# A change to a kernel

A Trainium2 kernel in raw Bass. Each change is traced through the code before it is run; then its result is given, and at the end why.

## The inputs

From the reference program:

~~~python
D_MODEL = 1024
BATCH = 1
SEQ = 512
DEPTH = 1
RET_HEADS = 4
RET_DK = 128
RET_DV = 256
RET_CHUNK = 128
ROPE_BASE = 10000.0
ATT_PATTERNS = ((128, 1), (512, 4), (2048, 16))
ATT_GROUPS = 3
ATT_HEADS_PER_GROUP = 4
ATT_HEADS = ATT_GROUPS * ATT_HEADS_PER_GROUP
ATT_DH = 128
ATT_QBLOCK = 128
REL_BUCKETS = 32
REL_MAX_EXACT = REL_BUCKETS // 2
REL_MAX_DIST = 2048
N_EXPERTS = 32
TOP_K = 4
D_EXPERT = D_MODEL
SWIGLU_LIMIT = 7.0
SWIGLU_ALPHA = 1.702
MOE_BLOCK = 128
EPS = 1e-6
GN_EPS = 1e-5
RET_QK_W = RET_HEADS * RET_DK
RET_V_W = RET_HEADS * RET_DV
ATT_W = ATT_HEADS * ATT_DH
ATT_OUT_W = ATT_HEADS_PER_GROUP * ATT_DH
IN_SPLITS = (RET_QK_W, RET_QK_W, RET_V_W, RET_V_W, ATT_W, ATT_W, ATT_W, D_MODEL, D_MODEL)
IN_W = 9728
MIX_WIDTH = D_MODEL
DA_HEADS = 4
DA_QK_DIM = 64
DA_V_DIM = 2 * DA_QK_DIM
DA_WIDTH = DA_HEADS * DA_V_DIM
GLA_HEADS = 4
GLA_V_DIM = 64
GLA_K_DIM = GLA_V_DIM // 2
GLA_WIDTH = GLA_HEADS * GLA_V_DIM
GLA_GATE_RANK = 16
GLA_GATE_NORM = 16.0
def setup_inputs(seed=0):
    out = dict(first_inputs(seed))
    for name, value in second_inputs(seed + 1).items():
        if name != "x":
            out[name + "_2"] = value
    for name, value in third_inputs(seed + 2).items():
        if name != "x":
            out[name + "_3"] = value
    return out
def setup_inputs(seed=0):
    import zlib
    import numpy as np
    out = dict(_drawn_inputs(seed))
    spreads = {}
    factors = {'b_mlp1': 5.074,
     'b_mlp2': 5.02,
     'rwkv_k_k_3': 6.966,
     'rwkv_ln_w_3': 8.0,
     'rwkv_ln_b_3': 8.0,
     'norm_final_3': 2.692}
    for name, (base, spread) in spreads.items():
        noise = np.random.default_rng([zlib.crc32(name.encode()), seed]).standard_normal(out[name].shape)
        drawn = base * np.exp(spread * noise) if base else spread * noise
        out[name] = jnp.asarray(drawn.astype(out[name].dtype))
    for name, factor in factors.items():
        out[name] = (out[name] * factor).astype(out[name].dtype)
    return out
~~~

## The kernel

This version passes the check below. Parts that the changes do not touch are left out, as marked.

~~~python
import math
from contextlib import ExitStack, contextmanager
from dataclasses import dataclass
from typing import Callable
import numpy as np
import concourse.bass as bass
from concourse import mybir
F32 = mybir.dt.float32
F32R = mybir.dt.float32r
I32 = mybir.dt.int32
ALU = mybir.AluOpType
ACT = mybir.ActivationFunctionType
AX = mybir.AxisListType.X
P = 128
D = 1024
S = 512
NT = S // P
KD = D // P
# ... lines 19 to 26 left out
SPILLS = S * TOPK // CAP - 1
FFN = 2816
FFN_T = FFN // P
RWKV_C = 32
SPLIT = ("ret", "gate_a", "ret_o", "att", "gate_b", "w_o", "b2_qkv", "b2_rest", "b2_out", "b2_up", "b2_down",
# ... lines 32 to 34 left out
        self.chunks, self.stages, self.span, self.slot_loads, self.landed_at = [], [], {}, [0] * RING, []
    def add(self, stage, chunk):
        n = len(self.chunks)
        first, _ = self.span.get(stage, (n, n))
        self.span[stage] = (first, n + 1)
# ... lines 40 to 45 left out
    parts, at = [], 0
# ... lines 47 to 52 left out
def rows(w, k0, nk, c0, n=512):
    return [(n, 0, n, w[k0 * P:(k0 + nk) * P, c0:c0 + n].rearrange("(k p) n -> p k n", p=P))]
class Kit:
    def __init__(self, nc, ctx, A, out, stream):
        self.nc, self.ctx, self.A, self.out, self.stream, self.scoped = nc, ctx, A, out, stream, []
# ... lines 58 to 60 left out
        self.hT = self.sb(ctx, "hT", [P, KD, S])
        self.ident = self.sb(ctx, "identity", [P, P])
        self.ones = self.sb(ctx, "ones", [P, P])
        self.ps = ctx.enter_context(nc.psum_tensor("psum", [P, 8, 512], F32))
        self.landed = [self.sem(f"slot{i}_landed") for i in range(RING)]
        self.w = self.sb(ctx, "split_w", [P, 2, 2, HALF], F32R)
        self.rounded, self.split, self.first_used = self.sem("rounded"), self.sem("split"), self.sem("first_used")
        split = [n for n, stage in enumerate(stream.stages) if stage in SPLIT]
        self.split_no = {n: i for i, n in enumerate(split)}
# ... lines 70 to 72 left out
        self.act_evac, self.act_evac_n = self.sem("act_evac"), 0
# ... lines 74 to 76 left out
        self.loads, self.loads_n = self.sem("loads"), 0
# ... lines 78 to 81 left out
    def joined(self):
        with self.nc.Block() as self.block:
            yield
        self.block = None
# ... lines 86 to 92 left out
    def sb(self, ctx, name, shape, dt=F32):
        return ctx.enter_context(self.nc.sbuf_tensor(name, shape, dt))
    def gap(self, ctx, name, nbytes, side="left"):
        ctx.enter_context(self.nc.sbuf_tensor(f"{name}_gap", [P, nbytes // 4], F32, side=side))
    def sem(self, name):
        sem = self.ctx.enter_context(self.nc.semaphore(name))
        self.scoped.append(sem)
        return sem
# ... lines 101 to 133 left out
    def issue(self, sp, n):
        for width, at, cols, src in self.stream.chunks[n]:
            nk = src.shape[1]
            dst = self.ring[:, n % RING, 0:nk * width].rearrange("p (k n) -> p k n", n=width)
            sp.dma_start(dst[:, :, at:at + cols], src).then_inc(self.landed[n % RING], 16)
    def refill(self, sp, first, last):
        for n in range(first, last):
            if n + RING < len(self.stream.chunks):
                sp.wait_ge(self.chunk_used, n + 1)
                self.issue(sp, n + RING)
    def idle(self, count, out):
        n = out.shape[-1]
        for _ in range(count):
            self.nc.tensor.matmul(out, self.w[:, 1, 0, 0:P], self.w[:, 1, 1, 0:n], start=True, stop=True)
    def wait_chunk(self, pe, n):
        pe.wait_ge(self.landed[n % RING], self.stream.landed_at[n])
    def use_T(self, pe, n, width, tile, src, out, last, m=P, sub=slice(None), nk=KD):
        w = self.slot(n, width)
        for k in range(nk):
            ins = self.nc.tensor.matmul(out, w[:, k, tile * P:tile * P + m], src[:, k, sub], start=(k == 0),
                                        stop=(k == nk - 1))
        if last:
            ins.then_inc(self.chunk_used, 1)
        return ins
def linear(K, stage, kind, src, per_unit, act=None, dve=None, act_runs_ahead=2):
# ... lines 159 to 165 left out
    act0, dve0 = K.act_evac_n, K.dve_evac_n
# ... lines 167 to 225 left out
        self.K, self.nc = K, K.nc
# ... lines 227 to 243 left out
        r0, nr, _ = self.halves_of(n)[place]
# ... lines 245 to 247 left out
        raw, high, _ = self.views(n, place)
# ... lines 249 to 261 left out
class Onward(SplitAhead):
    def __init__(self, K, stage, kind, pair, norm):
        self.first, self.kind, self.pair, self.norm = K.stream.span[stage][0], kind, pair, norm
        super().__init__(K, None)
        K.split_whole.add(self.first)
        K.multiplied.add((self.first, 0))
    def high(self, sc):
        self.make_high(sc, self.first, 1)
    def low(self, po, rows):
        if rows:
            po.wait_ge(self.norm.high, rows)
        self.make_low(po, self.first, 1)
    def products(self, pe):
        K, nc = self.K, self.nc
        n, lowered = self.first, self.norm.lowered
        _, nr, _ = self.halves_of(n)[0]
        pe.wait_ge(K.split, self.number(n, 0))
        w = K.w[:, 0, :, :].rearrange("p s (k n) -> p s k n", n=K.stream.chunks[n][0][0])
        if self.kind == "T":
            for k in range(nr):
                pe.wait_ge(lowered, max(2, k + 1))
                for tile in range(2):
                    for a, b in ((0, 0), (1, 0), (0, 1)):
                        ins = nc.tensor.matmul(K.ps[:, tile, :], w[:, a, k, tile * P:(tile + 1) * P],
                                               self.pair[:, b, k, :], start=(k + a + b == 0), stop=False)
        else:
            for t in range(NT):
                pe.wait_ge(lowered, max(t + 1, nr))
                for k in range(nr):
                    for a, b in ((0, 0), (1, 0), (0, 1)):
                        ins = nc.tensor.matmul(K.ps[:, t, :], self.pair[:, a, k, t * P:(t + 1) * P], w[:, b, k, :],
                                               start=(k + a + b == 0), stop=False)
        ins.then_inc(K.first_used, 1)
class Forward(SplitAhead):
    def __init__(self, K, stage, pair):
        self.first, self.pair = K.stream.span[stage][0], pair
# ... lines 298 to 305 left out
        K, n = self.K, self.first
        r0, nr, _ = self.halves_of(n)[place]
# ... lines 308 to 338 left out
        K, n, x = self.K, self.first, self.part_of(0)
# ... lines 340 to 349 left out
    def __init__(self, K, stage, last=None):
# ... lines 351 to 377 left out
    def rows(self, out, x, w, r0, nr, opens, closes):
        for k in range(nr):
            for a, b in ((0, 0), (1, 0), (0, 1)):
                ins = self.nc.tensor.matmul(out, x(a, r0 + k), w[:, b, k, :],
                                            start=(opens and r0 + k + a + b == 0),
                                            stop=(closes and r0 + k == KD - 1 and b == 1))
        return ins
    def tiles(self, pe, n, pair, out, count=2):
        nk = self.K.stream.chunks[n][0][3].shape[1]
        for r0, nr, place in self.halves[n]:
# ... lines 388 to 421 left out
def linear_split(K, stage, kind, src, per_unit, act=None, dve=None, act_runs_ahead=2, paired=True, tiles=None,
                 after=None, guests=(), lead=None, parts=None, hold=False, loads=None, onward=None,
                 source=None, aside=None, asked=False, vacated=None, entry=None, made=None):
# ... lines 425 to 432 left out
    act0, dve0 = K.act_evac_n, K.dve_evac_n
# ... lines 434 to 437 left out
        W = SplitWeights(K, stage)
# ... lines 439 to 604 left out
        def scalar(sc, follow=None):
# ... lines 606 to 617 left out
        def vector(ve, follow=None):
# ... lines 619 to 659 left out
    def __init__(self, K, name, vectors, ctx, cols=None):
        self.K, self.vectors, self.at, r = K, vectors, {}, 0
# ... lines 662 to 666 left out
        self.cols = K.sb(ctx, name, [P, r]) if cols is None else cols
        self.raw = K.sb(ctx, f"{name}_rows", [P, P])
        self.loaded, self.turned, self.copied = (K.sem(f"{name}_{s}") for s in ("loaded", "turned", "copied"))
# ... lines 670 to 674 left out
        K, r = self.K, self.n
# ... lines 676 to 681 left out
    def __init__(self, K, name, ctx, scale, shift, dst=None, pair=None, xn=None, junk=None):
        self.K, self.nc, self.scale, self.shift, self.dst, self.pair = K, K.nc, scale, shift, dst, pair
        self.name, n_ = name, lambda s: K.sem(f"{name}_{s}")
        self.x_ready, self.squared, self.summed, self.var, self.root = (
            n_(s) for s in ("x_ready", "squared", "summed", "var", "root"))
        self.inverted, self.normed, self.turned, self.high = (n_(s) for s in ("inverted", "normed", "turned", "high"))
        self.by_act, self.by_dve, self.lowered = n_("by_act"), n_("by_dve"), n_("lowered")
# ... lines 689 to 691 left out
        self.ss = K.sb(ctx, f"{name}_ss", [P, 2, NT])
# ... lines 693 to 705 left out
        nc, ss, x = self.nc, self.ss, self.K.x
# ... lines 707 to 727 left out
        nc, ss = self.nc, self.ss
# ... lines 729 to 772 left out
        nc, ss = self.nc, self.ss
# ... lines 774 to 791 left out
        bias = self.shift[:, k:k + 1] if self.shift is not None else 0.0
# ... lines 793 to 836 left out
        self.K, self.nc, self.c, self.bias_cols, self.bias = K, K.nc, c_cols, bias_cols, bias
# ... lines 838 to 840 left out
        self.sig_done, self.cs_done, self.evac, self.loaded = n_("sig"), n_("cs"), n_("evac"), n_("loaded")
        self.copied, self.summed, self.mods_ready = n_("copied"), n_("summed"), n_("mods_ready")
# ... lines 843 to 847 left out
        self.cols = K.sb(ctx, f"{stage}_cols", [P, 6, KD])
# ... lines 849 to 861 left out
        K, nc = self.K, self.nc
# ... lines 863 to 875 left out
        K, ahead = self.K, len(self.part_banks)
# ... lines 877 to 899 left out
        K, nc, out, s = self.K, self.nc, self.total(i), self.sections[i]
# ... lines 901 to 913 left out
        bias = lambda sec: self.bias_cols[:, KD * (2 * i + sec % 3):KD * (2 * i + sec % 3) + KD]
# ... lines 915 to 984 left out
        self.K, self.nc, self.gain = K, K.nc, gain
        n_ = lambda s: K.sem(f"{name}_{s}")
        self.x_ready, self.squared, self.summed, self.var, self.root = (
            n_(s) for s in ("x_ready", "squared", "summed", "var", "root"))
        self.inverted, self.done, self.loaded = n_("inverted"), n_("done"), n_("loaded")
        self.junk, self.gb = room[:, 0:2, :], room[:, 2:4, :].rearrange("p a n -> p (a n)")
        self.ss = K.sb(ctx, f"{name}_ss", [P, NT, 2])
# ... lines 992 to 1004 left out
        cols = slice(half * 512, half * 512 + 512)
# ... lines 1006 to 1018 left out
        ss = self.ss
# ... lines 1020 to 1031 left out
        self.K, self.nc, self.bias, self.lam, self.M, self.C3 = K, K.nc, bias, lam, M, C3
        self.r, self.gain, self.junk = r, gain, junk
        n_ = lambda s: K.sem(f"turnover_{s}")
        self.loaded, self.squared, self.scaled, self.summed, self.root, self.inverted, self.left = (
            n_(s) for s in ("loaded", "squared", "scaled", "summed", "root", "inverted", "left"))
# ... lines 1037 to 1043 left out
        K, nc = self.K, self.nc
# ... lines 1045 to 1062 left out
        K, nc, sums = self.K, self.nc, self.sums
# ... lines 1064 to 1085 left out
def enter_turned(K, dst, pair, asked):
    with ExitStack() as ctx:
        N = Norm(K, "b2_norm", ctx, K.mods3[:, 0, :], None, dst, pair, K.x)
        onward = Onward(K, "b2_qkv", "N", pair, N)
        with K.stage() as block:
            @block.sync
            def _(sp):
                for one in asked:
                    one.sp(sp)
            @block.gpsimd
            def _(po):
                onward.low(po, 0)
            @block.scalar
            def _(sc):
                N.act_evac(sc)
                onward.high(sc)
            @block.vector
            def _(ve):
                N.dve_evac(ve)
            @block.tensor
# ... lines 1106 to 1111 stand in the diff
    tiles, after = K.sem(f"{stage}_tiles"), norm or final
    gated = K.sem(f"{stage}_gated")
    if norm:
        norm.by_tile(gate is not None)
    def dve(j, banks, wait_tile):
        for t in range(NT):
            wait_tile(t)
            x = K.x[:, t, j * 512:(j + 1) * 512]
            if gate is not None:
                nc.vector.tensor_tensor(banks[:, t, :], banks[:, t, :], gate[:, j * 512:(j + 1) * 512], ALU.mult)\
                    .then_inc(gated, 1)
                nc.vector.wait_ge(gated, NT * j + t + 1)
            ins = nc.vector.tensor_tensor(x, banks[:, t, :], x, ALU.add)
            if after:
                ins.then_inc(after.x_ready, 1)
            if norm and j:
                norm.dve_tile(nc.vector, t)
    linear_split(K, stage, "N", src, per_unit, dve=dve, paired=False, tiles=tiles, after=after,
                 guests=guests, lead=lead, parts=parts, loads=loads, onward=onward, source=source, asked=asked,
                 vacated=vacated, entry=entry, made=made)
RH, RDK, RDV = 4, 128, 256
AH, AG = 4, 3
# ... lines 1134 to 1171 left out
    first, _ = K.stream.span["ret"]
# ... lines 1173 to 1181 left out
        raw, qk, t1 = K.hT[:, 0:2, :], K.hT[:, 2:4, :], K.hT[:, 4:6, :]
        y = K.hT[:, 6:8, :].rearrange("p a (t n) -> p (a t) n", n=RDV)
        W, onward = SplitWeights(K, "ret"), Forward(K, "gate_a", pair)
        v = K.sb(ctx, "ret_v", [P, NT, RDV])
        sg = spare[:, RH + 2:RH + 4, :].rearrange("p a (t n) -> p (a t) n", n=RDV)
# ... lines 1187 to 1191 left out
        bias = BiasTables(K, name, ctx, rel, hot, jobs, AG * AH, 2,
                          [K.hT[:, a:a + 3, :].rearrange("p a n -> p (a n)") for a in (5, 2)])
# ... lines 1194 to 1346 left out
    def vacated(pe, j):
        if j == 1:
            pe.wait_ge(low_done, RH)
# ... lines 1350 to 1923 left out
    def split(self, part, eng, u, js, ahead):
        for j in js:
            if j < PER:
                part(eng, u, j)
            elif ahead:
                part(eng, u + 1, j - PER)
# ... lines 1930 to 2342 left out
def block1(K):
    nc, A = K.nc, K.A
    with ExitStack() as ctx:
# ... lines 2346 to 2354 left out
        with nc.sbuf_tensor("b1_merged", [P, KD, S], F32) as merged:
# ... lines 2356 to 2358 left out
            with ExitStack() as mid:
# ... lines 2360 to 2379 left out
                with nc.sbuf_tensor("b1_attT", [P, AH, S], F32) as attT:
# ... lines 2381 to 2387 left out
                    with nc.sbuf_tensor("b1_gate_b", [P, KD, S], F32) as gb:
# ... lines 2389 to 2397 left out
            K.mods3 = K.later_ctx.enter_context(nc.sbuf_tensor("b3_mods", [P, 4, KD], F32, side="right"))
# ... lines 2399 to 2406 left out
        with ExitStack() as mctx:
# ... lines 2408 to 2410 left out
            rows = [nc.dram_tensor(f"moe_{s}_rows", (ROWS, D), F32, kind="Internal").ap() for s in ("h", "y")]
# ... lines 2412 to 2457 left out
DH, DQK, DV = 4, 64, 128
GH, GDK, GDV, GC = 4, 32, 64, 64
# ... lines 2460 to 2509 left out
def turn_tiles(K, name, sources, dests, scale=None):
    nc = K.nc
    turned, copied = K.sem(f"{name}_turned"), K.sem(f"{name}_copied")
    with K.stage() as block:
        @block.tensor
        def _(pe):
            for i, src in enumerate(sources):
                if i >= 8:
                    pe.wait_ge(copied, i - 7)
                for t in range(NT):
                    ins = nc.tensor.transpose(K.ps[:, i % 8, t * P:(t + 1) * P], src(t), K.ident[:, :])
                ins.then_inc(turned, 1)
        @block.scalar
        def _(sc):
            for i, dst in enumerate(dests):
                sc.wait_ge(turned, i + 1)
# ... lines 2526 to 2535 stand in the diff
    with ExitStack() as ctx:
        s = K.sb(ctx, f"{name}_s", [P, 2, 2, S])
        w = K.sb(ctx, f"{name}_w", [P, 2, S])
        pT = K.sb(ctx, f"{name}_pTs", [P, S])
# ... lines 2540 to 2543 left out
        section = lambda u: u - BEGIN if 0 <= u - BEGIN < 12 else None
        with K.stage() as block:
            @block.sync
            def _(sp):
                G.sp(sp)
                K.refill(sp, mod_first, mod_last)
            @block.gpsimd
            def _(po):
                ahead.low_ahead(po)
            @block.tensor
            def _(pe):
                def score(u):
                    h, i = u // NT, u % NT
                    if u >= 2:
                        pe.wait_ge(biased, u - 1)
                    for m in range(2):
                        r = slice(m * DQK, (m + 1) * DQK)
# ... lines 2561 to 2566 stand in the diff
                for u in range(U):
                    h, i = u // NT, u % NT
                    if u:
                        pe.wait_ge(pT_ready, u)
                    if u < 2 or u >= U - 2:
                        K.idle(6, ps[:, 4, 0:384])
                    pe.wait_ge(mixed, u + 1)
# ... lines 2574 to 2581 left out
                    pe.wait_ge(pT_ready, u + 1)
                    if u:
                        pe.wait_ge(stored, u)
# ... lines 2585 to 2592 left out
            def _(sc):
                def soften(u):
                    b, n = u % 2, (u % NT + 1) * P
                    sc.wait_ge(maxed, u + 1)
                    for m in range(2):
                        nc.scalar.activation(s[:, b, m, 0:n], s[:, b, m, 0:n], ACT.Exp, bias=nm[:, b, m:m + 1],
                                             scale=1.0, accum_out=l[:, b, m:m + 1]).then_inc(softmax, 1)
                soften(0)
                soften(1)
                for u in range(U):
# ... lines 2603 to 2605 left out
                    if u:
                        sc.wait_ge(av, u)
                    nc.scalar.activation(pT[:, 0:n], ps[:, 4, 0:n], ACT.Copy).then_inc(pT_ready, 1)
# ... lines 2609 to 2612 left out
                    sc.wait_ge(av, u + 1)
# ... lines 2614 to 2620 stand in the diff
                def soften(u):
                    h, i = u // NT, u % NT
                    n, b = (i + 1) * P, u % 2
                    ve.wait_ge(scores, u + 1)
                    if u >= 2:
                        ve.wait_ge(mixed, u - 1)
                    nc.vector.tensor_tensor(s[:, b, :, 0:n], ps[:, 2 * b:2 * b + 2, 0:n],
                                            TB[:, h, (3 - i) * P:].unsqueeze(1).to_broadcast([P, 2, n]), ALU.add)\
                        .then_inc(biased, 1)
# ... lines 2630 to 2635 stand in the diff
                    n, b = (u % NT + 1) * P, u % 2
                    ve.wait_ge(softmax, 2 * u + 2)
                    K.dve_link(nc.vector.reciprocal(l[:, b, :], l[:, b, :]))
                    K.dve_link(nc.vector.tensor_tensor(l[:, b, 1:2], l[:, b, 1:2], neg_lam, ALU.mult))
# ... lines 2640 to 2642 left out
                    nc.vector.scalar_tensor_tensor(w[:, b, 0:n], s[:, b, 1, 0:n], l[:, b, 1:2], w[:, b, 0:n],
                                                   ALU.mult, ALU.add).then_inc(mixed, 1)
                    if u + 2 < U:
                        soften(u + 2)
                    if u and section(u - 1) is not None:
# ... lines 2648 to 2653 stand in the diff
        sb = lambda name, shape: ctx.enter_context(K.nc.sbuf_tensor(f"tail_{name}", shape, F32, side="right"))
# ... lines 2655 to 2658 left out
        self.gn, self.sg = sb("gn", [P, 1]), sb("sg", [P, 1])
# ... lines 2660 to 2671 left out
def rest_projections(K, pair, rest, glrT, qk, qkT, gq, r, bias):
    nc, ps = K.nc, K.ps
    first, last = K.stream.span["b2_rest"]
    lr, end = K.stream.span["b2_lr"]
    var, root, squared, normed, turned, copied, lr_copied, row_done, row_copied = (
        K.sem(f"rest_{n}") for n in "var root squared normed turned copied lr row rowcopied".split())
    act0, groups = K.act_evac_n, 2 * NT * 8
    with ExitStack() as ctx:
        W = SplitWeights(K, "b2_rest")
        ms, sd = K.sb(ctx, "rest_ms", [P, groups]), K.sb(ctx, "rest_sd", [P, groups])
# ... lines 2682 to 2688 stand in the diff
                bias.sp_spread(sp)
# ... lines 2690 to 2692 left out
            def _(po):
# ... lines 2694 to 2717 stand in the diff
                        pe.wait_ge(K.act_evac, act0 + 4)
                    if i == 7:
                        pe.wait_ge(lr_copied, 1)
                    for t in range(NT):
                        ins = nc.tensor.transpose(ps[:, turn_bank[i], t * P:(t + 1) * P],
                                                  qk[:, i // DH, t, (i % DH) * P:(i % DH + 1) * P], K.ident[:, :])
                    ins.then_inc(turned, 1)
            @block.scalar
            def _(sc):
                def evacuate(j):
                    sc.wait_ge(K.chunk_used, first + j + 1)
                    if j == 3:
                        sc.wait_ge(squared, 1)
# ... lines 2731 to 2737 stand in the diff
                    W.act_high(sc, first + j, 0)
# ... lines 2739 to 2745 left out
                for i in range(2 * DH):
                    sc.wait_ge(turned, i + 1)
                    nc.scalar.activation(qkT[:, i // DH, i % DH, :], ps[:, turn_bank[i], :], ACT.Identity,
                                         scale=gq if i < DH else 1.0, bias=0.0).then_inc(copied, 1)
# ... lines 2750 to 2756 stand in the diff
                    ins = nc.vector.tensor_reduce(ms[:, 8 * i:8 * i + 8], sq, AX, ALU.add)
                    if i < 2 * NT - 1:
                        K.dve_link(ins)
                ins.then_inc(squared, 1)
                ve.wait_ge(squared, 1)
# ... lines 2762 to 2764 left out
                nc.vector.tensor_tensor(view, view, ms[:, :].unsqueeze(2).to_broadcast([P, groups, DQK]), ALU.mult)\
# ... lines 2766 to 2774 stand in the diff
    kv_done, kv_used, state_ready, o_done = (K.sem(f"gla_{n}") for n in "kv kv_used state o".split())
    pooled, pool_copied, pool_mixed, pool_out = (K.sem(f"pool_{n}") for n in "pooled copied mixed out".split())
# ... lines 2777 to 2782 stand in the diff
    flat = lambda a: a[:, :, :].rearrange("p t n -> p (t n)")
    with ExitStack() as ctx:
        z, az, la, el = (qk[:, 1, t, :].rearrange("p (t n) -> p t n", n=W) for t in range(NT))
        eb, en = K.sb(ctx, "gla_eb", [P, NT, W]), K.sb(ctx, "gla_en", [P, NT, W])
        qT, kT = K.sb(ctx, "gla_qT", [P, S]), K.sb(ctx, "gla_kT", [P, S])
        at = K.sb(ctx, "gla_at", [P, NT, GH, P])
# ... lines 2789 to 2792 left out
        pT = K.sb(ctx, "pool_T", [P, 2, S])
# ... lines 2794 to 2799 left out
        with K.stage() as block:
            @block.tensor
            def _(pe):
                pe.wait_ge(K.loads, K.loads_n)
                for t in range(NT):
# ... lines 2805 to 2810 stand in the diff
                        out = ps[r, 6 + g // 2, i * P:(i + 1) * P]
                        ins = nc.tensor.matmul(out, u[:, i, g * 64:(g + 1) * 64], G.band[:, g, 0 if i == 0 else 1, :],
                                               start=True, stop=(i == 0))
                        if i:
                            ins = nc.tensor.matmul(out, u[:, i - 1, g * 64:(g + 1) * 64], G.band[:, g, 2, :],
# ... lines 2816 to 2885 left out
                K.idle(14, ps[:, 0, 0:384])
                for half in range(2):
                    pe.wait_ge(g_normed, half + 1)
                    for i in range(2):
                        for t in (2 * half, 2 * half + 1):
                            ins = nc.tensor.transpose(ps[:, i, t * P:(t + 1) * P], b_out[:, t, i * P:(i + 1) * P],
                                                      K.ident[:, :])
                        if half:
                            ins.then_inc(g_turned, 1)
                K.idle(8, ps[:, 2, 0:384])
            @block.scalar
            def _(sc):
                sc.wait_ge(absd, 1)
                nc.scalar.activation(flat(az), flat(az), ACT.Exp, scale=-1.0).then_inc(ln_in, 1)
# ... lines 2900 to 2902 left out
                nc.scalar.activation(pT[:, :, :], ps[:, 6:8, :], ACT.Copy).then_inc(pool_copied, 1)
                sc.wait_ge(cum, 1)
                nc.scalar.activation(flat(eb), ps[:, 1, :], ACT.Exp).then_inc(expd, 1)
                nc.scalar.activation(flat(en), ps[:, 1, :], ACT.Exp, scale=-1.0).then_inc(expd, 1)
# ... lines 2907 to 2911 left out
                for i in range(2):
                    nc.scalar.activation(mixedT[:, 6 + i, :], ps[:, 6 + i, :], ACT.Identity, scale=pool_scale[:, i:i + 1],
                                         bias=0.0).then_inc(pool_out, 1)
                sc.wait_ge(turned, 1)
                nc.scalar.activation(qT[:, :], ps[:, 4, :], ACT.Copy)
                nc.scalar.activation(kT[:, :], ps[:, 5, :], ACT.Copy).then_inc(qkT_ready, 1)
# ... lines 2918 to 2924 stand in the diff
                    if half:
                        sc.wait_ge(g_gated, 1)
                    nc.scalar.activation(sq_half(half), ps[:, 2 + half, :], ACT.Square).then_inc(g_squared, 1)
# ... lines 2928 to 2936 stand in the diff
                K.dve_link(nc.vector.tensor_scalar(G.sg[:, :], G.sg[:, :], 1.0 - LAM_INIT, None, ALU.mult))
                nc.vector.tensor_tensor(G.tri[:, 2, :], G.tri[:, 1, :], G.tri[:, 0, :], ALU.subtract)\
                    .then_inc(after_ready, 1)
                ve.wait_ge(zdone, 1)
                K.dve_link(nc.vector.tensor_tensor(z, ps[:, 0, :].rearrange("p (t n) -> p t n", n=W),
                                                   G.gb[:, :].unsqueeze(1).to_broadcast([P, NT, W]), ALU.add))
# ... lines 2943 to 2993 left out
                for half in range(2):
                    part = by_head(rows_of(b_out, half))
# ... lines 2996 to 3003 stand in the diff
        return nc.scalar.activation(sg[:, j % 2, :, :], banks[:, 0:2, :], ACT.Sigmoid)
# ... lines 3005 to 3011 stand in the diff
    def __init__(self, K, ctx):
# ... lines 3013 to 3017 left out
        right = lambda name, shape: ctx.enter_context(K.nc.sbuf_tensor(f"b3_{name}", shape, F32, side="right"))
        cols = right("cols", [P, sum(v.shape[0] for _, v in vectors) // P])
# ... lines 3020 to 3024 left out
def block2(K):
    nc, A = K.nc, K.A
    with ExitStack() as ctx:
        K.later = Later(K, K.later_ctx)
        C = Columns(K, "b2_cols", [("g1", A["attn_norm_g_2"][0]), ("g2", A["ffn_norm_g_2"][0]),
# ... lines 3030 to 3033 left out
        with ExitStack() as mix:
            qk = K.sb(mix, "b2_qk", [P, 2, NT, 512])
            v = K.sb(mix, "b2_v", [P, NT, 512])
            rest = K.sb(mix, "b2_rest", [P, 4, NT, 256])
            glrT = K.sb(mix, "b2_glrT", [16, S])
            ss = K.sb(mix, "b2_ss", [P, NT, DH])
            right = mix.enter_context(ExitStack())
            da = mix.enter_context(ExitStack())
            TB = K.sb(da, "b2_TB", [P, DH, S])
            lam = Lambda(K, da)
# ... lines 3044 to 3047 left out
            with ExitStack() as heads:
# ... lines 3049 to 3051 left out
                bias = BiasTables(K, "b2_bias", heads, A["rel_bias_2"], A["k_hot2"],
                                  [(h, 0, 640, 1, 127, TB[:, h, :]) for h in range(DH)], DH, 4,
# ... lines 3054 to 3086 stand in the diff
C3_MQ, C3_MK, C3_MV = 2564, 2820, 3076
RW_T = 4
RW_H = 8
CT = P // RWKV_C
DECAY_SCALE = -math.exp(-0.5)
GN_EPS_3 = 64e-5
LEVELS = (2, 4, 8, 16)
# ... lines 3094 to 3106 left out
class Prepare:
    def __init__(self, K, ctx, keep, feat, col):
# ... lines 3109 to 3120 left out
        right = lambda name, shape: keep.enter_context(K.nc.sbuf_tensor(f"b3_{name}", shape, F32, side="right"))
# ... lines 3122 to 3371 left out
                def idle(count):
                    for _ in range(count):
                        nc.tensor.matmul(ps[:, 7, 128:512], K.w[:, 0, 0, 0:P], K.w[:, 0, 1, 0:384], start=True, stop=True)
# ... lines 3375 to 3788 left out
def rwkv_finish(K, y, ya, R, col, out, source, taps, left):
# ... lines 3790 to 3799 left out
    with ExitStack() as ctx:
# ... lines 3801 to 3806 left out
        with K.stage() as block:
# ... lines 3808 to 3879 left out
            def _(ve):
# ... lines 3881 to 3889 left out
                def normalise(h):
                    ve.wait_ge(root, h + 1)
                    K.dve_link(nc.vector.reciprocal(ms[:, h, :], sd[:, h, :]))
                    nc.vector.tensor_tensor(part(y, h), part(y, h), spread(ms, h), ALU.mult).then_inc(normed, 1)
# ... lines 3894 to 3908 left out
                        .then_inc(finished, 1)
# ... lines 3910 to 3916 stand in the diff
    copied, conv, sig, made = (K.sem(f"cu_{n}") for n in "copied conv sig made".split())
    u = K.sb(ctx, "cu_u", [P, 2, 4, S + 2])
    c, sg = K.hT[:, 0:4, :], K.hT[:, 4:6, :]
    W = SplitWeights(K, stage)
# ... lines 3921 to 3926 stand in the diff
            b = 4 * (j % 2)
# ... lines 3928 to 3985 left out
def block3(K):
    nc, A = K.nc, K.A
    with ExitStack() as ctx:
        gates, mods, col = K.later.gates, K.later.mods, K.later.col
        ya, ffn = K.sb(ctx, "b3_ya", [P, NT, 512]), ctx.enter_context(ExitStack())
        with ExitStack() as mix:
            early = mix.enter_context(ExitStack())
            feat = K.sb(early, "b3_feat", [P, 14, S])
            with ExitStack() as att:
# ... lines 3995 to 3999 left out
                with K.pair_ctx:
# ... lines 4001 to 4005 left out
                    shifted_features(K, pair, feat, col("mu", 14), F,
                                     lambda pe, j: pe.wait_ge(K.act_evac, act0 + 5 + j // 2))
# ... lines 4008 to 4016 left out
            taps = (Columns(K, "b3_cw01", [("0", A["conv_w_3"][0, 0]), ("1", A["conv_w_3"][0, 1])], ffn),
                    Columns(K, "b3_cw2b", [("2", A["conv_w_3"][0, 2]), ("b", A["conv_b_3"][0])], ffn))
            finished = rwkv_finish(K, y, ya, R, col, K.hT, source, taps, left)
        with ffn:
            with ExitStack() as leave:
                norm = Norm(K, "b3_norm2", leave, mods[:, 2, :], mods[:, 3, :], K.hT, pair)
                add_residual(K, "b3_out", K.hT, 2, gate=gates[:, 0, :], norm=norm, guests=taps, asked=True,
# ... lines 4024 to 4035 stand in the diff
    large = exact + (np.log(d / np.float32(exact)) / np.float32(math.log(max_dist / exact)) * np.float32(16))\
# ... lines 4037 to 4143 left out
~~~

## The check

Each version is built for the chip and then run in the instruction-level simulator with its race detector on. The run must end, and the outputs must be finite and agree with the reference within bounds. A version can fail by a data race, a semaphore race, a deadlock, NaN or inf, wrong values, a read of memory that it has not written, or a refusal by the build. The simulator fills memory that was never written with NaN and refuses most reads of bytes that still belong to an earlier tile.

## Change 1, to the kernel above

~~~diff
--- before.py
+++ after.py
@@ -1106,6 +1106,7 @@
             def _(pe):
                 pe.nop().then_inc(N.turned, KD)
                 onward.products(pe)
+    return N.lowered
 def add_residual(K, stage, src, per_unit, gate=None, norm=None, final=None, guests=(), lead=None, parts=None, loads=None,
                  onward=None, source=None, asked=False, vacated=None, entry=None, made=None):
     nc = K.nc
@@ -2526,10 +2527,10 @@
                 s = scale(i) if scale else None
                 nc.scalar.activation(dst, K.ps[:, i % 8, :], ACT.Identity, scale=s if s is not None else 1.0, bias=0.0)\
                     .then_inc(copied, 1)
-def diff_attention(K, name, qT, kT, v, TB, neg_lam, a_out, ss, M, G):
+def diff_attention(K, name, qT, kT, v, TB, neg_lam, a_out, ss, M, G, heads_turned, tables):
     nc, ps = K.nc, K.ps
-    scores, biased, maxed, softmax, mixed, turned, pT_ready, av, stored = (
-        K.sem(f"{name}_{n}") for n in "scores biased maxed softmax mixed turned pT av stored".split())
+    scores, biased, maxed, softmax, mixed, turned, pT_ready, av, stored, squared = (
+        K.sem(f"{name}_{n}") for n in "scores biased maxed softmax mixed turned pT av stored squared".split())
     U, BEGIN = DH * NT, 1
     mod_first, mod_last = K.stream.span["mod3"]
     ahead = SplitAhead(K, mod_last)
@@ -2561,6 +2562,7 @@
                         ins = nc.tensor.matmul(ps[:, 2 * (u % 2) + m, 0:(i + 1) * P], qT[r, h, i * P:(i + 1) * P],
                                                kT[r, h, 0:(i + 1) * P], start=True, stop=True)
                     ins.then_inc(scores, 1)
+                pe.wait_ge(heads_turned, 2 * DH)
                 score(0)
                 score(1)
                 M.pe_begin(pe)
@@ -2614,7 +2616,7 @@
                     nc.scalar.activation(a_out[:, i, h * DV:(h + 1) * DV], av_out(u), ACT.Copy).then_inc(stored, 1)
                     sc.wait_ge(stored, u + 1)
                     nc.scalar.activation(junk[:, :], a_out[:, i, h * DV:(h + 1) * DV], ACT.Square,
-                                         accum_out=ss[:, i, h:h + 1])
+                                         accum_out=ss[:, i, h:h + 1]).then_inc(squared, 1)
                 ahead.high_ahead(sc)
             @block.vector
             def _(ve):
@@ -2630,6 +2632,7 @@
                     ve.wait_ge(biased, u + 1)
                     K.dve_link(nc.vector.tensor_reduce(nm[:, b, :], s[:, b, :, 0:n], AX, ALU.max))
                     nc.vector.tensor_scalar(nm[:, b, :], nm[:, b, :], -1.0, None, ALU.mult).then_inc(maxed, 1)
+                ve.wait_ge(tables.spread, 16 * len(tables.jobs))
                 soften(0)
                 soften(1)
                 for u in range(U):
@@ -2648,6 +2651,7 @@
                         M.dve_section(ve, section(u - 1))
                 for i in range(2):
                     M.dve_mods(ve, i)
+    return stored, squared
 class TailConstants:
     def __init__(self, K, ctx):
         self.K = K
@@ -2682,7 +2686,8 @@
         r16 = K.sb(ctx, "rest_r16", [16, S])
         sq = rest[:, 3, 0:2, :].rearrange("p t (g d) -> p (t g) d", d=DQK)
         view = qk[:, :, :, :].rearrange("p a t (g d) -> p (a t g) d", d=DQK)
-        turn_bank = (1, 2, 3, 4, 5, 6, 7, 0)
+        turn_bank = (5, 6, 7, 0, 1, 2, 3, 4)
+        bank_of = lambda j: 4 * ((j + 1) % 2)
         with K.stage() as block:
             @block.sync
             def _(sp):
@@ -2694,24 +2699,23 @@
                 W.pool(po)
             @block.tensor
             def _(pe):
-                for t in range(NT):
-                    ins = nc.tensor.matmul(ps[0:16, 4, t * P:(t + 1) * P], r[:, 1, t:t + 1].to_broadcast([P, 16]),
-                                           K.ident[:, :], start=True, stop=True)
-                ins.then_inc(row_done, 1)
                 for j in range(4):
+                    pe.wait_ge(K.act_evac, act0 + j - 1)
                     if j == 1:
+                        for t in range(NT):
+                            ins = nc.tensor.matmul(ps[0:16, 0, t * P:(t + 1) * P], r[:, 1, t:t + 1].to_broadcast([P, 16]),
+                                                   K.ident[:, :], start=True, stop=True)
+                        ins.then_inc(row_done, 1)
                         pe.wait_ge(row_copied, 1)
-                    if j >= 2:
-                        pe.wait_ge(K.act_evac, act0 + j - 1)
                     for r0, nr, place in W.halves[first + j]:
                         w = W.ready(pe, first + j, place)
                         for t in range(NT):
-                            ins = W.rows(ps[:, 4 * (j % 2) + t, 0:256], lambda a, k: pair[:, a, k, t * P:(t + 1) * P], w,
+                            ins = W.rows(ps[:, bank_of(j) + t, 0:256], lambda a, k: pair[:, a, k, t * P:(t + 1) * P], w,
                                          r0, nr, True, True)
                         W.used(ins, place)
                 K.wait_chunk(pe, lr)
                 pe.wait_ge(K.act_evac, act0 + 3)
-                K.use_T(pe, lr, 16, 0, K.hT, ps[0:16, 0, :], True, m=16)
+                K.use_T(pe, lr, 16, 0, K.hT, ps[0:16, 4, :], True, m=16)
                 pe.wait_ge(normed, 1)
                 for i in range(2 * DH):
                     if i == 3:
@@ -2731,7 +2735,7 @@
                     if j == 1:
                         sc.wait_ge(bias.stored, 16)
                     for t in range(NT):
-                        ins = nc.scalar.activation(rest[:, j, t, :], ps[:, 4 * (j % 2) + t, 0:256], ACT.Copy,
+                        ins = nc.scalar.activation(rest[:, j, t, :], ps[:, bank_of(j) + t, 0:256], ACT.Copy,
                                                    scale=r[:, 1, t:t + 1])
                     ins.then_inc(K.act_evac, 1)
                 for j in range(4):
@@ -2750,7 +2754,7 @@
             @block.vector
             def _(ve):
                 ve.wait_ge(row_done, 1)
-                nc.vector.tensor_copy(r16[:, :], ps[0:16, 4, :]).then_inc(row_copied, 1)
+                nc.vector.tensor_copy(r16[:, :], ps[0:16, 0, :]).then_inc(row_copied, 1)
                 for i in range(2 * NT):
                     part = view[:, 8 * i:8 * i + 8, :]
                     K.dve_link(nc.vector.tensor_tensor(sq, part, part, ALU.mult))
@@ -2766,9 +2770,10 @@
                     .then_inc(normed, 1)
                 ve.wait_ge(K.chunk_used, lr + 1)
                 ve.wait_ge(row_copied, 1)
-                nc.vector.tensor_tensor(glrT[:, :], ps[0:16, 0, :], r16[:, :], ALU.mult).then_inc(lr_copied, 1)
+                nc.vector.tensor_tensor(glrT[:, :], ps[0:16, 4, :], r16[:, :], ALU.mult).then_inc(lr_copied, 1)
     K.act_evac_n += 4
-def mixture_tail(K, G, glrT, qk, rest, ss, pool_scale, mixedT):
+    return copied
+def mixture_tail(K, G, glrT, qk, rest, ss, pool_scale, mixedT, M, stored, squared):
     nc, ps = K.nc, K.ps
     zdone, absd, ln_in, lndone, la_ready, cum, after_ready, expd, decd, qk_ready, turned, qkT_ready, scored, masked = (
         K.sem(f"gla_{n}") for n in "z abs ln_in ln la cum after exp dec qk turned qkT scored masked".split())
@@ -2777,6 +2782,7 @@
     a_var, a_root, a_normed, a_turned = (K.sem(f"subln_{n}") for n in "var root normed turned".split())
     gated, g_var, g_root, g_normed, g_turned = (K.sem(f"glan_{n}") for n in "gated var root normed turned".split())
     g_gated, g_squared = K.sem("glan_gateddone"), K.sem("glan_squared")
+    rows_done, last_row = K.sem("tail_rows"), K.sem("tail_last_row")
     W = GH * GDK
     a_out = qk[:, 0, :, :]
     gqk, gv, gr, u = (rest[:, i, :, :] for i in range(4))
@@ -2805,6 +2811,8 @@
                     ins = nc.tensor.matmul(ps[:, 0, t * W:(t + 1) * W], glrT[:, t * P:(t + 1) * P], G.gw[:, :],
                                            start=True, stop=True)
                 ins.then_inc(zdone, 1)
+                pe.wait_ge(M.evac, 12)
+                pe.wait_ge(stored, DH * NT)
                 for g in range(4):
                     r = slice((g % 2) * 64, (g % 2) * 64 + 64)
                     for i in range(NT):
@@ -2918,7 +2926,8 @@
                 nc.scalar.activation(flat(gate), flat(gr), ACT.Sigmoid).then_inc(gated, 1)
                 for i in range(DH):
                     sc.wait_ge(a_turned, i + 1)
-                    nc.scalar.activation(mixedT[:, i, :], ps[:, 4 + i, :], ACT.Identity, scale=G.sg[:, :], bias=0.0)
+                    nc.scalar.activation(mixedT[:, i, :], ps[:, 4 + i, :], ACT.Identity, scale=G.sg[:, :], bias=0.0)\
+                        .then_inc(rows_done, 1)
                 K.act_root_table(gsd)
                 for half in range(2):
                     sc.wait_ge(o_done, half + 1)
@@ -2928,9 +2937,10 @@
                 sc.wait_ge(g_var, 1)
                 nc.scalar.activation(gsd[:, :], gms[:, :], ACT.Sqrt).then_inc(g_root, 1)
                 sc.wait_ge(g_turned, 1)
-                nc.scalar.activation(mixedT[:, 4, :], ps[:, 0, :], ACT.Copy, scale=G.gn[:, 0:1])
+                nc.scalar.activation(mixedT[:, 4, :], ps[:, 0, :], ACT.Copy, scale=G.gn[:, 0:1]).then_inc(rows_done, 1)
             @block.vector
             def _(ve):
+                ve.wait_ge(squared, DH * NT)
                 nc.vector.tensor_scalar(ms[:, :], ss[:, :, :].rearrange("p t h -> p (t h)"), 1.0 / DV, EPS, ALU.mult,
                                         ALU.add).then_inc(a_var, 1)
                 ve.wait_ge(K.loads, K.loads_n)
@@ -2996,8 +3006,9 @@
                     nc.vector.tensor_tensor(part, part, gms[:, 8 * half:8 * half + 8].unsqueeze(2)
                                             .to_broadcast([P, NT * GH // 2, GDV]), ALU.mult).then_inc(g_normed, 1)
                 ve.wait_ge(g_turned, 2)
-                nc.vector.tensor_scalar(mixedT[:, 5, :], ps[:, 1, :], G.gn[:, 0:1], None, ALU.mult)
-def swiglu_up(K, stage, ctx, pair, ffT):
+                nc.vector.tensor_scalar(mixedT[:, 5, :], ps[:, 1, :], G.gn[:, 0:1], None, ALU.mult).then_inc(last_row, 1)
+    return rows_done, last_row, pool_out
+def swiglu_up(K, stage, ctx, pair, ffT, lowered):
     nc = K.nc
     sg = K.sb(ctx, f"{stage}_sig", [P, 2, 2, S])
     def act(j, banks):
@@ -3005,7 +3016,8 @@
     def dve(j, banks):
         K.dve_link(nc.vector.tensor_tensor(sg[:, j % 2, :, :], sg[:, j % 2, :, :], banks[:, 0:2, :], ALU.mult))
         return nc.vector.tensor_tensor(ffT[:, 2 * j:2 * j + 2, :], sg[:, j % 2, :, :], banks[:, 2:4, :], ALU.mult)
-    return linear_split(K, stage, "T", pair, 2, act=act, dve=dve, hold=True)
+    return linear_split(K, stage, "T", pair, 2, act=act, dve=dve, hold=True,
+                        vacated=lambda pe, j: pe.wait_ge(lowered, KD))
 def parts_in(pair):
     return lambda place: pair[:, :, 4 * place:4 * place + 2, :]
 class Later:
@@ -3054,33 +3066,48 @@
                                   [a.rearrange("p t n -> p (t n)") for a in (rest[:, 0, :, :], rest[:, 1, :, :])])
                 flat = [rest[:, n, :, :].rearrange("p t n -> p (t n)") for n in (2, 3)]
                 over = Turnover(K, bias, lam, M, C3, r, v[:, 0:2, :].rearrange("p t n -> p (t n)"), lambda n: flat[n % 2])
-                enter_turned(K, K.hT, pair, (bias, over, C, C3))
+                joint = ctx.enter_context(ExitStack())
+                joint.enter_context(K.joined())
+                lowered, act0 = enter_turned(K, K.hT, pair, (bias, over, C, C3)), K.act_evac_n
                 dests = [qk[:, 0, :, :], qk[:, 1, :, :], v[:, :, :]]
                 def scaled(j, b):
                     for t in range(NT):
                         ins = nc.scalar.activation(dests[j][:, t, :], b[:, t, :], ACT.Copy, scale=r[:, 1, t:t + 1])
                     return ins
                 linear_split(K, "b2_qkv", "N", pair, 2, act=scaled, guests=(C, C3, bias), loads=over,
-                             asked=True)
+                             asked=True, vacated=lambda pe, j: pe.wait_ge(lowered, KD))
                 qkT = K.hT[:, :, :].rearrange("p (a h) n -> p a h n", a=2)
-                rest_projections(K, pair, rest, glrT, qk, qkT, lam.gq[:, 0:1], r, bias)
+                heads_turned = rest_projections(K, pair, rest, glrT, qk, qkT, lam.gq[:, 0:1], r, bias)
             G = TailConstants(K, right)
-            diff_attention(K, "da", qkT[:, 0, :, :], qkT[:, 1, :, :], v, TB, lam.neg[:, :], qk[:, 0, :, :], ss, M, G)
+            stored, squared = diff_attention(K, "da", qkT[:, 0, :, :], qkT[:, 1, :, :], v, TB, lam.neg[:, :], qk[:, 0, :, :], ss, M, G,
+                           heads_turned, bias)
             da.close()
-            mixture_tail(K, G, glrT, qk, rest, ss, cols[:, at["pool"]:at["pool"] + 2], mixedT)
+            rows_done, last_row, pool_rows = mixture_tail(K, G, glrT, qk, rest, ss, cols[:, at["pool"]:at["pool"] + 2],
+                                                          mixedT, M, stored, squared)
             right.close()
         K.gap(K.pair_ctx, "pair", 320, "right")
         pair = K.pair = K.pair_ctx.enter_context(nc.sbuf_tensor("pair", [P, 2, KD, S], F32R, side="right"))
         with ExitStack() as leave:
             norm = Norm(K, "b2_norm2", leave, cols[:, at["g2"]:at["g2"] + KD], None, None, pair)
-            add_residual(K, "b2_out", mixedT, 2, norm=norm, onward=Onward(K, "b2_up", "T", pair, norm))
+            def rows_made(sc, rows):
+                sc.wait_ge(rows_done, min(rows, DH + 1))
+                if rows > DH + 1:
+                    sc.wait_ge(last_row, 1)
+                if rows == KD:
+                    sc.wait_ge(pool_rows, 2)
+            def vacated(pe, j):
+                pe.wait_ge(rows_done, DH + 1)
+                pe.wait_ge(last_row, 1)
+            add_residual(K, "b2_out", mixedT, 2, norm=norm, onward=Onward(K, "b2_up", "T", pair, norm), vacated=vacated,
+                         made=rows_made)
         with nc.sbuf_tensor("b2_ffT", [P, FFN_T, S], F32) as ffT, ExitStack() as leave:
-            up = swiglu_up(K, "b2_up", leave, pair, ffT)
+            up = swiglu_up(K, "b2_up", leave, pair, ffT, norm.lowered)
             by_tiles = lambda rows: rows.rearrange("p (t a) n -> p t (a n)", t=NT)
             norm = Norm(K, "b3_norm", leave, K.later.mods[:, 0, :], K.later.mods[:, 1, :], K.hT, pair,
                         by_tiles(ffT[:, 0:KD, :]), by_tiles(K.hT[:, :, :]))
             add_residual(K, "b2_down", ffT, 6, norm=norm, lead=up, parts=parts_in(pair),
                          onward=Onward(K, "b3_qk", "T", pair, norm))
+            joint.close()
 HD = 64
 C3_FQ, C3_FK, C3_FV, C3_FF = 0, 256, 512, 768
 C3_RW = 772
@@ -3910,7 +3937,7 @@
                 ve.wait_ge(finished, 2)
                 source.low(ve, 1)
     return finished
-def conv_up(K, stage, ctx, pair, cw, ffT):
+def conv_up(K, stage, ctx, pair, cw, ffT, lowered):
     nc = K.nc
     first, last = K.stream.span[stage]
     units = FFN_T // 2
@@ -3921,6 +3948,7 @@
     def sync(sp):
         K.refill(sp, first, last)
     def tensor(pe):
+        pe.wait_ge(lowered, KD)
         for j in range(units):
             if j >= 2:
                 pe.wait_ge(copied, j - 1)
@@ -4024,12 +4052,13 @@
                              onward=Onward(K, "b3_up", "T", pair, norm), source=source,
                              vacated=lambda pe, j: pe.wait_ge(finished, RW_T),
                              made=lambda sc, rows: sc.wait_ge(finished, min(rows - 2, RW_T)))
-                joint.close()
             ffT = K.sb(ffn, "b3_ffT", [P, FFN_T, S])
             n = 2 * FFN_T
-            up = conv_up(K, "b3_up", ffn, pair, lambda j: taps[j // 2].cols[:, (j % 2) * n:(j % 2 + 1) * n], ffT)
+            up = conv_up(K, "b3_up", ffn, pair, lambda j: taps[j // 2].cols[:, (j % 2) * n:(j % 2 + 1) * n], ffT,
+                         norm.lowered)
             add_residual(K, "b3_down", ffT, 6, gate=gates[:, 1, :],
                          final=Final(K, "b3_final", ffn, A["norm_final_3"], ya), lead=up, parts=parts_in(pair))
+            joint.close()
 def t5_bucket(dist, max_dist):
     exact = 16
     d = np.maximum(dist, 1).astype(np.float32)
~~~

### Trace

1. The diff, in order.
 - `enter_turned` returns `N.lowered`.
 - `diff_attention` gains `heads_turned`, `tables` and a `squared` semaphore. PE waits for `2 * DH` = 8, DVE waits for `tables.spread`, and `stored, squared` is returned.
 - `rest_projections` moves its banks: `turn_bank` is rotated, `bank_of` is added, the row matmuls go to bank 0 inside j = 1, and `lr` goes to bank 4. It returns `copied`.
 - `mixture_tail` gains waits on `M.evac`, `stored` and `squared`, plus the semaphores `rows_done` and `last_row`.
 - `swiglu_up` and `b2_qkv` gain a `vacated` wait on `lowered`.
 - `block2` opens one joined Block from `enter_turned` through `b2_down`. `b2_out` gets `vacated` and `made`.
 - `conv_up` waits for `lowered`, and block 3's `joint.close()` moves past `b3_down`.

2. Joining removes the barriers between stages. Each border must now be ordered by semaphores, including for SBUF reused after an ExitStack closes.

3. Border `enter_turned` to `b2_qkv`. Onward kind "N" fills banks 0..3 with the first part, using `pair` rows as they are lowered. PE then waits for `lowered` >= 8 before a unit. That covers every row of `pair` and the norm's scratch, since lowering a row is the last step on it. The increments of `lowered` are in the left-out Norm lines; `products` itself waits for `max(t + 1, nr)` on the same semaphore, which fits a count by rows.

4. Border `b2_qkv` to `rest_projections`, PSUM. The three qkv units use banks 0-3, 4-7, 0-3 and raise `act_evac` to act0.
 - j = 0: `bank_of(0)` = 4*(1%2) = 4. The wait is act0 - 1, so qkv unit 1 has left banks 4-7.
 - j = 1: bank 0. The wait is act0, so qkv unit 2 has left banks 0-3. The row matmuls then use bank 0, `row_done` rises, DVE copies `ps[0:16, 0, :]`, and PE waits for `row_copied` before reusing the bank.
 - j = 2: bank 4, wait act0 + 1, which is rest unit 0.
 - j = 3: bank 0, wait act0 + 2, which is rest unit 1.
 ACT reads `bank_of(j) + t` in the same map.

5. `lr` writes bank 4 after act0 + 3, when unit 2 has left banks 4-7. The transposes run i = 0, 1, 2 in banks 5, 6, 7 (same wait), i = 3..6 in banks 0..3 after act0 + 4, and i = 7 in bank 4 after `lr_copied`. DVE reads bank 4 for `glrT`. No bank is met by two engines.

6. Does DVE read `qk` too early in rest? `ve.wait_ge(row_done, 1)` comes first. `row_done` now comes after PE's wait for act0, so all `dests` are written. `r[:, 1]` was read by the same `scaled` activations, so it is complete before PE reads it. Moving the row matmuls carries this order.

7. Scratch in `rest`: `evacuate(0)` writes `rest[:, 0]`, which BiasTables used. Its stored wait stands only at j = 1. PE's bias work is a guest of `b2_qkv` and precedes `chunk_used` of rest on the same queue; the detailed use of the two rows is left out. `rest[:, 3]` is guarded by `squared`. `Turnover` uses `rest[:, 2:4]` and yields `r`, which the qkv evacuations need.

8. Border rest to `diff_attention`. `copied` reaches 2*DH = 8 and PE waits for 8 before `score(0)`. All `qkT` rows are then written, and i = 7 needed `lr_copied`, so the `r16` reader is done too. DVE's first write of `s` waits for `scores`, so it is behind all of this. ACT waits for `maxed`. `TB` is written by the spread DMAs: DVE waits for 16 per job, the full count, which the Trainium skill (DMA page) requires. `jobs` and `spread` are set in left-out lines.

9. `G.sp(sp)` loads constants into right-side memory that may have held `pair`. On the SP queue it follows rest's left-out refill lines. If those cover the stage, `chunk_used` of the last unit comes after PE's last read of `pair`. The printed `refill` waits for `chunk_used` n + 1, so the mechanism is present.

10. Border to `mixture_tail`. PE writes bank 0 for `z`. The last scores there were u = 14, and PE has passed `mixed` >= 16, after DVE read them. Pool products in banks 6-7 wait for `M.evac` >= 12 (sections 0..11, from `u - BEGIN` < 12) and `stored` >= 16. `stored` also covers `a_out` and its bank. DVE reads `ss` after `squared` = 16, one increment for each of 16 units. Since `squared` = 16 comes after the last `av`, PE's reads of `w` and `pT` are finished before tail scratch is written. ACT first waits for `absd`, later in DVE's stream than its work on `s` and `w`.

11. Border to `b2_out`. `rows_done` rises four times for rows 0-3 and once for row 4, giving DH + 1 = 5. `last_row` = 1 is row 5, and `pool_out` = 2 is rows 6-7. `rows_made` for 2 waits 2; for 4 waits 4; for 6 waits 5 and `last_row`; for 8 adds `pool_rows` 2. PE's `vacated` waits for 5 and `last_row`, so banks 0 and 1 are free. Banks 6-7 were read by ACT before its row 4. None of the thresholds exceeds its supply.

12. Could the source splits of `b2_out` overwrite tail memory? ACT leaves the tail after `g_turned` >= 1, when PE may still be reading `b_out` for i = 1. ACT's high halves of rows 0-3 need only `rows_done`, which ACT itself made. If the split buffer overlaps `b_out`, two PE transposes are unordered with it. Both the placement of `b_out` and that of the buffer are left out, so this stays an open exposure, not a finding.

13. `b2_up`: the `lowered` >= 8 wait covers `pair` and norm2's scratch before `ffT` is written through PE results. `joint.close()` comes while `ffT` is still allocated. The new `pair` replaces `G`; its writes follow `x`, which follows `last_row`, DVE's last read of `G.gn`.

14. Block 3: `conv_up` waits for `lowered` before any product. ACT and DVE writes that depend on PE follow. Zeroing of the two edge columns of `u`, if any precedes them, is in left-out lines. `Final` reuses `ya`, whose readers precede `finished`. How many semaphores one joined Block holds cannot be formed from the printed lines.

15. Weighing: PSUM banks, counts and cross-stage reads all close. The riskiest new access is the early split of `mixedT` beside the last tail reads; rows 4-7 are closed by `rows_done`, `last_row` and `pool_rows`, and only an unseen overlap would break rows 0-3. No printed line gives a certain fault, so the forecast is a pass, with a data race through reused SBUF as the main alternative.

Verdict before the run: it passes the check (chance of passing: 66 in 100).

### Result

The version failed with a data race.

~~~text
RaceCondition: Single-core race (core 0)
WRITE(tail_band) without proper synchronization with prior op READ(rest_r16) which is DVE instruction #1561, but this WRITE is only synchronized with DVE instructions through #1558. The current op is SDMA packets on HWDGE queue of SP (qSPDynamicHW) engines 0,1,2,3,4,5,6,7,8,9,10,11,12,13,14,15 (#624 on engine 0).
Prior Instruction I-8613 : DVE TensorTensor wait:S[rest_rowcopied]>=1 out=[dt.float32@b2_glrT_set:[[512, 16], [1, 512]]] in=[dt.float32@psum_set+2048:[[4096, 16], [1, 512]], dt.float32@rest_r16_set:[[512, 16], [1, 512]]] op=AluOpType.mult  update:S[rest_lr]++1
Current Instruction I-8620 :  SP DMACopy out=[dt.float32@tail_band_set:[[1536, 128], [1, 1536]]] in=[dt.float32@in_k_pool_set:[[1536, 128], [1, 1536]]] queue=qSPDynamicHW mode=Copy oob_is_err=True cce_op=AluOpType.bypass single_packet=False ant_dge_precooked=True  update:S[loads]+=16
~~~

## Trying a fix

The SP copy that fills `tail_band` overwrites `rest_r16` while DVE product #1561, which writes `b2_glrT` and raises `rest_lr`, may still read it; the copy is ordered only through #1558. `G.sp(sp)` has no wait. Once the change joined the stages, no barrier stands before it, and no printed wait orders it behind the product that follows `chunk_used` of `lr`. The repair must order the tail constants that reuse rest's freed scratch behind rest's readers. `heads_turned` at `2 * DH` does: transpose 7 waits for `lr_copied`, `normed` precedes all transposes, and ACT raises the eighth count afterwards. The added `rows_made` has a similar gap: rows 0-3 may be split after `g_turned` 1 while PE reads `b_out`, which likely shares reused SBUF. `last_row` follows both turns.

~~~diff
--- before.py
+++ after.py
@@ -2547,4 +2547,5 @@
             @block.sync
             def _(sp):
+                sp.wait_ge(heads_turned, 2 * DH)
                 G.sp(sp)
                 K.refill(sp, mod_first, mod_last)
@@ -3092,6 +3093,5 @@
             def rows_made(sc, rows):
                 sc.wait_ge(rows_done, min(rows, DH + 1))
-                if rows > DH + 1:
-                    sc.wait_ge(last_row, 1)
+                sc.wait_ge(last_row, 1)
                 if rows == KD:
                     sc.wait_ge(pool_rows, 2)
~~~

The SP wait puts the whole constant load behind DVE's read of `rest_r16` and the eight head copies. Those need no chunk that the later `mod3` refill issues, so it should not deadlock. ACT's wait for `last_row` needs only tail work and stays within its single increment. No space is added. The main risk is another reused-SBUF or semaphore race further along the long joined Blocks, hidden by this first stop; many of those lines are left out. Chance of passing: 66 in 100.

The patched version failed with a data race.

~~~text
RaceCondition: Single-core race (core 0)
WRITE(split_w) without proper synchronization with prior op READ(split_w) which is PE instruction #10179, but this WRITE is only synchronized with PE instructions through #10171.
Prior Instruction I-9806 :  PE Matmult out=[dt.float32@psum_set+1024:[[4096, 128], [1, 384]]] in=[dt.float32r@split_w_set+3072:[[4096, 128], [1, 384]], dt.float32r@split_w_set+2048:[[4096, 128], [1, 128]]] start_tensor_calc=True stop_tensor_calc=True tile_size=(128, 128) tile_position=(0, 0) 
Current Instruction I-10258 : ACT Activation wait:S[chunk_used]>=90 out=[dt.float32r@split_w_set+2048:[[4096, 128], [1, 1024]]] in=[dt.float32@ring_set+3072:[[12288, 128], [1, 1024]], 0, 1, 0] func=ActivationFunctionType.Copy  update:S[rounded]++1
~~~

### A second try, on top of the first

The first fault is gone; the run now stops on one that it hid. PE #10179 is a filler matmul: it writes `psum` bank 2, columns 0 to 383, and reads `split_w` at 2048 and 3072, the halves `w[:, 1, 0]` and `w[:, 1, 1]`. That fits the eighth product of `K.idle(8, ps[:, 2, 0:384])`, which closes `mixture_tail`; eight before it, #10171 is the last transpose into `g_turned`. ACT's rounding writes 2048 onwards after only the transposes. The fillers signal nothing; the removed barrier held them. Opening one Block across `block2` set this off. ACT needs a signal from the last filler before its next split. A third `g_turned` increment supplies it in PE order. Pool's low half likely follows through `rounded`. The other printed `K.idle` calls precede signalled PE work.

~~~diff
--- before.py
+++ after.py
@@ -2902,5 +2902,7 @@
                         if half:
                             ins.then_inc(g_turned, 1)
-                K.idle(8, ps[:, 2, 0:384])
+                K.idle(7, ps[:, 2, 0:384])
+                nc.tensor.matmul(ps[:, 2, 0:384], K.w[:, 1, 0, 0:P], K.w[:, 1, 1, 0:384], start=True, stop=True)\
+                    .then_inc(g_turned, 1)
             @block.scalar
             def _(sc):
@@ -2940,4 +2942,5 @@
                 sc.wait_ge(g_turned, 1)
                 nc.scalar.activation(mixedT[:, 4, :], ps[:, 0, :], ACT.Copy, scale=G.gn[:, 0:1]).then_inc(rows_done, 1)
+                sc.wait_ge(g_turned, 3)
             @block.vector
             def _(ve):
~~~

ACT now passes the tail only after all eight fillers, so its split cannot overwrite their operands. The supply of `g_turned` is exactly 3, and the third increment follows the two that earlier waits count, so no semaphore race arises. The fillers wait on nothing from ACT's last step, so no deadlock follows. The borders into `b2_out`, `b2_up` and the lengthened block 3 have not yet been reached; a further hidden race there is the main risk. Chance of passing: 58 in 100.

The patched version passed the check.

The run confirms both reported pairs closed, in the simulator with its race detector on; the patched version was not run on a chip. The patch cures them. "The borders into `b2_out`" were not all unreached: run two had stopped at ACT's split after the tail. The early `last_row` wait guessed at where `b_out` lies, which left-out lines decide. The passing run had both waits, so it does not show that this one is needed; for PE's reads of `b_out` it is not, since `g_turned` at 3 already covers them. The first try's "`G.sp(sp)` has no wait" also went beyond the print: the body of `G.sp` is left out, and the message shows only that the `tail_band` copy has none.

## Why change 1 failed

Two rules decide the case. A write into reused bytes must be ordered after the old tile's last reader; this comes from the first message and from the freed allocation, since `rest_projections` closes its ExitStack before `G = TailConstants(K, right)`. And an unsignalled read is still a read: the printed `K.idle` multiplies from `self.w[:, 1, 0, 0:P]` and `self.w[:, 1, 1, 0:n]`, so a write into those halves must come after the last such matmul, whose result nobody uses. The second message supplies that rule.

In the kernel before the change these stages did not share the joined Block; the Block border likely separated them in both cases.

A chip could be harmed too: the Trainium skill's architecture overview calls unsynced concurrent access a real hazard, and `glrT` could take band values. In the second pair the overwritten bytes feed only filler products, whose result nobody uses. Not run.

The trace in hindsight. Step 9 missed the first fault. It looked straight at `G.sp(sp)` but asked only about old `pair` bytes and PE's reads, and took "the mechanism is present" from `refill`. `chunk_used` counts PE products and says nothing of DVE's later read.

Step 8 had found that `lr_copied` covers the `r16` reader, but only along PE, ACT and DVE. SP takes no part in that chain, although step 2 had set this very duty for reused SBUF. No wait stands before the printed call `G.sp(sp)`; that the copy itself has none, and that the two allocations overlap, is known only from the message.

Step 12 came near the second fault. It saw that ACT leaves the tail on `g_turned` >= 1 with PE still at work, but asked only about `b_out`. It passed over `K.idle(8, ps[:, 2, 0:384])`, the last PE work of the stage, whose operands stand in the printed `idle`. No message names `b_out`, and the patched version orders PE's reads of it all the same.

Step 15's claim that the cross-stage reads all close was therefore false, and its riskiest access was not one of the two that failed, though it named reused SBUF as the main alternative. That fits the first fault only: the second lies within one tensor, `split_w`, which was never freed. The bank map of steps 4 and 5 and the thresholds of step 11 recount correctly.

To carry over. When stages are joined into one Block, check each queue of the new stage, the DMA queue above all, for its own ordering after the last reads and writes, on every engine, of scratch freed by the old stage. A chain that ends on PE does not hold SP, and a PE counter does not cover a DVE read that waits for that same count. Count filler matmuls as readers too: no work of another engine is ordered after those that an engine issues behind its last signal.
